# A change to a kernel

A Trainium2 kernel in raw Bass. Each change is traced through the code before it is run; then its result is given, and at the end why.

## The inputs

From the reference program:

~~~python
D_MODEL = 1024
BATCH = 1
SEQ = 128
DEPTH = 2
DEC_BATCH = 1
DEC_SEQ = 512
PAST_LEN = 128
GRID_W = 64
N_HEADS = 8
QK_NOPE = 64
QK_ROPE = 32
V_DIM = 64
Q_RANK = 384
KV_RANK = 256
ROPE_BASE = 10000.0
Q_BLOCK = 128
HY_WIDTH = 512
HY_ORDER = 2
HY_BANDS = 16
HY_EMB = 1 + 2 * HY_BANDS
HY_HIDDEN = 64
SHORT_K = 3
P_HEADS = 8
N_KEYS = 128
N_EXPERTS = N_KEYS * N_KEYS
KEY_DIM = 256
KEY_HALF = KEY_DIM // 2
P_TOPK = 16
TOK_BLOCK = 128
IN_COLS = Q_RANK + KV_RANK + QK_ROPE + (HY_ORDER + 1) * HY_WIDTH + 2 * D_MODEL
EPS = 1e-6
kernel_name = 'hybrid_mla_hyena_peer_diffusion_step'
_drawn_inputs = setup_inputs
def setup_inputs(seed: int = 0) -> dict:
    key = jax.random.key(seed)
    ks = iter(jax.random.split(key, 40))
    def nrm(shape, s):
        return jax.random.normal(next(ks), shape, jnp.float32) * s
    D = D_MODEL
    return {
        'x_prompt': nrm((BATCH, SEQ, D), 1.0),
        'x_sample': nrm((DEC_BATCH, DEC_SEQ, D), 1.0),
        'cache_ckv': nrm((DEC_BATCH, DEPTH, PAST_LEN, KV_RANK), 1.0),
        'cache_krope': nrm((DEC_BATCH, DEPTH, PAST_LEN, QK_ROPE), 1.0),
        'c': nrm((DEC_BATCH, D), 1.0),
        'c_ctx': nrm((D,), 1.0),
        'w_ada': nrm((DEPTH, D, 6 * D), 0.5 * D ** -0.5),
        'b_ada': nrm((DEPTH, 6 * D), 0.01),
        'norm_mix': 1.0 + nrm((DEPTH, D), 0.02),
        'norm_ffn': 1.0 + nrm((DEPTH, D), 0.02),
        'w_in': nrm((DEPTH, D, IN_COLS), D ** -0.5),
        'q_norm': 1.0 + nrm((DEPTH, Q_RANK), 0.02),
        'kv_norm': 1.0 + nrm((DEPTH, KV_RANK), 0.02),
        'w_uq': nrm((DEPTH, Q_RANK, N_HEADS * (QK_NOPE + QK_ROPE)), Q_RANK ** -0.5),
        'w_ukv': nrm((DEPTH, KV_RANK, N_HEADS * (QK_NOPE + V_DIM)), KV_RANK ** -0.5),
        'w_oa': nrm((DEPTH, N_HEADS * V_DIM, D), (N_HEADS * V_DIM) ** -0.5),
        'w_ob': nrm((DEPTH, HY_WIDTH, D), HY_WIDTH ** -0.5),
        'w_out': nrm((DEPTH, D, D), D ** -0.5),
        'hy_conv_w': nrm((DEPTH, SHORT_K, (HY_ORDER + 1) * HY_WIDTH), SHORT_K ** -0.5),
        'hy_conv_b': nrm((DEPTH, (HY_ORDER + 1) * HY_WIDTH), 0.01),
        'hy_w1': nrm((DEPTH, HY_EMB, HY_HIDDEN), HY_EMB ** -0.5),
        'hy_b1': nrm((DEPTH, HY_HIDDEN), 0.1),
        'hy_w2': nrm((DEPTH, HY_HIDDEN, HY_HIDDEN), HY_HIDDEN ** -0.5),
        'hy_b2': nrm((DEPTH, HY_HIDDEN), 0.1),
        'hy_w3': nrm((DEPTH, HY_HIDDEN, HY_ORDER * 2 * HY_WIDTH), 0.1 * HY_HIDDEN ** -0.5),
        'hy_decay': jax.random.uniform(next(ks), (DEPTH, HY_ORDER, 2, HY_WIDTH), jnp.float32, 1.0, 10.0),
        'hy_bias': nrm((DEPTH, HY_ORDER, HY_WIDTH), 0.1),
        'peer_wq': nrm((DEPTH, D, P_HEADS * KEY_DIM), D ** -0.5),
        'peer_keys': nrm((DEPTH, P_HEADS, 2, N_KEYS, KEY_HALF), KEY_HALF ** -0.5),
        'peer_u': nrm((DEPTH, N_EXPERTS, D), D ** -0.5),
        'peer_v': nrm((DEPTH, N_EXPERTS, D), P_HEADS ** -0.5),
        'final_norm': 1.0 + nrm((D,), 0.02),
    }
def setup_inputs(seed=0):
    import zlib
    import numpy as np
    out = dict(_drawn_inputs(seed))
    spreads = {}
    factors = {'cache_ckv': 5.988,
     'cache_krope': 8.0,
     'b_ada': 3.922,
     'norm_mix': 2.967,
     'norm_ffn': 4.453,
     'q_norm': 8.0,
     'kv_norm': 2.831,
     'hy_conv_b': 6.536,
     'final_norm': 2.899}
    for name, (base, spread) in spreads.items():
        noise = np.random.default_rng([zlib.crc32(name.encode()), seed]).standard_normal(out[name].shape)
        drawn = base * np.exp(spread * noise) if base else spread * noise
        out[name] = __import__('jax').numpy.asarray(drawn.astype(out[name].dtype))
    for name, factor in factors.items():
        out[name] = (out[name] * factor).astype(out[name].dtype)
    return out
~~~

## The kernel

This version passes the check below. Parts that the changes do not touch are left out, as marked.

~~~python
import math
from contextlib import ExitStack
from itertools import chain
import concourse.bass as bass
import numpy as np
from concourse import mybir
D, KD = 1024, 8
DEPTH, SEQ, DEC_SEQ, PAST, GRID_W = 2, 128, 512, 128, 64
NH, NOPE, ROPE, VD, QR, KVR = 8, 64, 32, 64, 384, 256
HQ = NOPE + ROPE
HYW, HID, EMB, BANDS = 512, 64, 33, 16
PH, NK, TOPK = 8, 128, 16
# ... lines 13 to 15 left out
HY0, GT0 = QR + KVR + ROPE, QR + KVR + ROPE + 3 * HYW
EPS = 1e-6
TILES = (SEQ + DEC_SEQ) // 128
SLOTS = PH * TOPK
NB = 8
HALF = 2
GROUPS = NB // HALF
TOKEN = 4 // HALF
HALVES = SLOTS // HALF
PAIRS = SLOTS // 2
UNITS = 4
STEPS_S = (TILES - 1) * HALVES
TOKENS_S, TOKENS = STEPS_S // TOKEN, HALVES // TOKEN
# ... lines 29 to 45 left out
class Group:
    def __init__(self, name):
        self.name, self.latent = name, name == "s"
        self.t0, self.nt, self.nk, self.gi = (1, 4, 5, 1) if self.latent else (0, 1, 1, 0)
        self.T, self.TK = self.nt * 128, self.nk * 128
# ... lines 51 to 96 left out
    def pace(self):
        nt, k = self.nt, self.T / 512
        at = [20 * k] + [10] * nt + [15] + [8] * nt + [8, 10] + [4.5] * (NH * nt) + [10] + [8 * k + 2] * (8 if self.latent else 12)
        for o in (0, 1):
            if self.latent:
                at += [10] + [3.6] * 4 + ([10.5] * EARLY if o else [8] * 4) + [6] * 4
            else:
                at += [25] + [3.6] * 2 + [4, 7] + [3] * 4
# ... lines 105 to 111 stand in the diff
        out.append(dict(at))
        for n, v in g.totals().items():
            at[n] += v
    return out
START = starts()
def weight_loads():
# ... lines 118 to 125 stand in the diff
        out += [((d, "qc"), KD * QR, None, free("qkv_ps", 2 * nt)), ((d, "kvc"), KD * (KVR + ROPE), None, free("qkv_ps", 2 * nt)),
                ((d, "uq"), 3 * 768, None, free("q_ps", nt)), ((d, "ukv"), 2048, None, free("v_ps", nk_of(g)))]
# ... lines 128 to 150 left out
    for n, (key, words, fixed, _) in enumerate(loads):
# ... lines 152 to 168 left out
    used, pe_n, dve_n, out, before, last = [0] * NB, 0, 0, {}, {}, {}
# ... lines 170 to 174 left out
    for layer in range(DEPTH):
# ... lines 176 to 188 left out
SLOT, OCCUPIED = expert_slots()
def of_tile(layer, t, who):
    return [n for n in range((t - 1) * SLOTS, t * SLOTS) if SLOT["s", layer, n][2] == who]
def spread(pace, first, steps, end):
    order, done, at, whole = [], 0, 0.0, sum(pace[first:]) * end
    for k, us in enumerate(pace):
        order.append("D")
        if k >= first:
            at += us
            while done < steps and (done + 0.5) * whole / steps <= at:
                order.append("E")
                done += 1
    return order + ["E"] * (steps - done)
# ... lines 202 to 212 stand in the diff
        end = sum(pace[:wq]) / sum(pace)
        order = spread(pace, 0 if layer else 5, UNITS * (PAIRS + 1), end - 0.005)
# ... lines 215 to 219 left out
        for k in (16, 15, 14, 13, 12, 10, 8, 6):
            order[at[wq + k] + 1:at[wq + k] + 1] = ["V"]
        order[at[wq + 4] + 1:at[wq + 4] + 1] = ["G"]
# ... lines 223 to 243 stand in the diff
def dense_first(order):
    out, at = [], 0
    for name in order:
# ... lines 247 to 249 left out
        elif name == "V":
            at = len(out)
            out.append(name)
        else:
# ... lines 254 to 260 stand in the diff
    f32, u32, i32 = mybir.dt.float32, mybir.dt.uint32, mybir.dt.int32
    ALU, ACT, AX = mybir.AluOpType, mybir.ActivationFunctionType, mybir.AxisListType
    ctx = ExitStack()
    with ctx:
        def sb(name, words, dt=f32, parts=128):
            return ctx.enter_context(nc.sbuf_tensor("sb_" + name, [parts, words], dt))
        xflat = sb("x", TILES * D)
        x = xflat[:, :].rearrange("p (t d) -> p t d", d=D)
        hT = sb("hT", KD * 512)
        g2 = sb("g2", 2 * D)[:, :].rearrange("p (g d) -> p g d", g=2)
        ring = sb("ring", RING)
        gbufs = sb("gbufs", 4 * 2 * D)
        keep = sb("keep", 4096)
        h2p = sb("h2p", D)
        arena = sb("arena", ARENA)
        dgeflat = sb("dge", NB * 128)
        eacc = sb("eacc", D)[:, :]
        idx = sb("idx", TILES * SLOTS, u32)
# ... lines 279 to 287 stand in the diff
        negt = sb("negt", TILES)
        convw = sb("convw", 48)[:, :].rearrange("p (m v) -> p m v", v=4)
        fw1, fw2, fb = sb("fw1", HID, parts=EMB), sb("fw2", HID, parts=HID), sb("fb", 2, parts=HID)
# ... lines 291 to 296 left out
        ps = ctx.enter_context(nc.psum_tensor("ps", [128, 8, 512], f32))
# ... lines 298 to 301 left out
        Z = {n: sem(n) for n in SHARED_SEMS}
        gath = [sem(f"gath{b}") for b in range(NB)]
        S = {n: sem("g_" + n) for n in GROUP_SEMS}
# ... lines 305 to 356 left out
        arow = hT[0:2, 0:1024].rearrange("p (i n) -> p i n", i=4)
# ... lines 358 to 381 left out
        class Filters:
# ... lines 383 to 386 left out
            ftmp, f1T = a3(8192, 3, DEC_SEQ)[0:HID], arena[0:HID, 9728:9728 + DEC_SEQ]
            f2T, zT = dgeflat[0:HID, 0:DEC_SEQ], dgeflat[0:EMB, 512:512 + DEC_SEQ]
            w3, hyb = arena[0:HID, 12288:13312], arena[0:1, 13312:13824]
# ... lines 390 to 395 stand in the diff
        gbuf = [gbufs[:, i * 2 * D:(i + 1) * 2 * D] for i in range(4)] + [a(8192 + i * 2 * D, 2 * D) for i in range(4)]
        def weights(key, m, n=8):
            words, at = n * m, PLACED[key][1]
# ... lines 399 to 409 left out
        def freed(n):
            name, value = LOADS[n][3]
            return (Z[name] if name == "ada_ps" else S[name]), value
# ... lines 413 to 425 stand in the diff
                        parts["P"] = dense(2 * layer + 2)
                    parts["E"], parts["V"] = expert_step("p", layer), expert_step("s", layer)
                    parts["G"] = first_gathers(layer)
                    if layer == 0:
                        parts["R0"] = chain(route(0, 0), route(0, 1))
                    for tile in range(1, TILES):
                        parts[f"R{tile}"] = route(tile, layer)
                for name in dense_first(order) if ahead else order:
                    next(parts[name])
                for name in set(order):
                    assert next(parts[name], parts) is parts, (kind, layer, name)
# ... lines 437 to 439 left out
        @block.sync
        def _(sp):
# ... lines 442 to 448 stand in the diff
            def source(key):
                d, kind = key[0], key[1]
                layer, g = DENSE[d]
                packed = {"ada": 256, "hy": 256, "ga": 256, "gb": 256, "oab": 256, "out": 256, "wq": 256, "qc": QR, "kvc": KVR + ROPE, "ukv": 1024, "uq": 768}
# ... lines 453 to 463 left out
            def filter_loads(d, o):
                layer, g = DENSE[d]
                v = views[g.name]
                sp.dma_start(v.w3, I["hy_w3"][layer][:, o * 1024:(o + 1) * 1024]).then_inc(Z["lw3"], 16)
                sp.dma_start(v.hyb, I["hy_bias"][layer][:, o * HYW:(o + 1) * HYW]).then_inc(Z["lw3"], 16)
                sp.dma_start(v.decay_flat, I["decay"][2 * layer + o].partition_broadcast(128)).then_inc(Z["ldec1" if o else "ldec0"], 16)
            for n, (key, words, fixed, _) in enumerate(LOADS):
# ... lines 471 to 485 stand in the diff
                    sp.dma_start(v.ckvn[:, 0, :], I["cache_ckv"][layer]).then_inc(S["ctx"], 16)
                    sp.dma_start(krp[:, 0, NOPE:HQ], I["cache_kr"][layer]).then_inc(S["ctx"], 16)
                if kind == "K" and fixed is not None:
# ... lines 489 to 496 stand in the diff
                    if g.latent:
                        sp.wait_ge(*at("mg", KD))
                    else:
                        sp.wait_ge(*at("h2", g.nt))
                for old in PLACED[key][2]:
                    sp.wait_ge(*freed(old))
                src, (rows, m) = source(key)
                if kind == "keys":
                    sp.dma_start(weights(key, m, rows), src).then_inc(Z["lkeys"], 16)
                    continue
                turn = TURN_OF[n]
                if turn >= LOAD_SEMS:
                    sp.wait_ge(*freed(TURN[turn - LOAD_SEMS]))
                sp.dma_start(weights(key, m, rows), src).then_inc(load_sem[turn % LOAD_SEMS], 16)
                if kind == "uq" and not g.latent:
                    v = views["p"]
                    sp.wait_ge(*at("cn", 1))
                    sp.dma_start(O["ckv"][layer], v.ckvn[:, 0, :]).then_inc(S["state"], 16)
                    sp.dma_start(O["kr"][layer], krp[:, 0, NOPE:HQ]).then_inc(S["state"], 16)
                if kind == "hy" and key[2] == 3 and not g.latent:
                    sp.wait_ge(*at("attn", g.nt))
                    sp.wait_ge(*at("tra", g.nt))
                    sp.wait_ge(*at("state", 32))
                    filter_loads(d, 0)
                if kind == "dft":
                    sp.wait_ge(*at("Yc", g.ny))
                    filter_loads(d, 1)
            sp.wait_ge(S["qh_ps"], START[-1]["qh_ps"] + NHP)
            sp.dma_start(hT[:, 0:D], I["final_norm"].partition_broadcast(128)).then_inc(final, 16)
            for t in range(TILES):
                sp.wait_ge(Z["y_done"], t + 1)
                sp.dma_start(O["y"][t * 128:t * 128 + 128, :], x[:, t, :]).then_inc(final, 16)
            sp.wait_ge(final, 16 * (TILES + 1))
        @block.tensor
        def _(pe):
            busy = {}
            def claim(bank, s, value):
                if bank in busy:
                    pe.wait_ge(*busy[bank])
                busy[bank] = (s, value)
# ... lines 537 to 557 stand in the diff
                        m.then_inc(Z["ada_tr"], 1)
                    yield
            def transform(w, r, kc, src, bank):
# ... lines 561 to 565 left out
                return m
            def dense(d):
                layer, g = DENSE[d]
# ... lines 569 to 577 stand in the diff
                    claim(g.lo(c), *at("hT1", c + 1))
                    for j in range(nt):
                        m = pe.transpose(ps[:, g.lo(c), j * 128:j * 128 + 128], v.xn[:, j, c * 128:c * 128 + 128], ident[:, :])
                    m.then_inc(s["tr1"], 1)
                yield
                pe.wait_ge(*loaded((d, "qc")))
# ... lines 584 to 716 left out
                def short_convolution(blocks):
                    for i in blocks:
                        pe.wait_ge(*loaded((d, "hy", i)))
                        w = weights((d, "hy", i), 256)
                        for c in (0, 1):
# ... lines 722 to 727 left out
                            if c and i < 2 and not g.latent:
# ... lines 729 to 733 left out
                                fw, src = (fw2[:, :], v.f1T) if i else (fw1[:, :], zTp[:, :])
# ... lines 735 to 740 left out
                def turn_u(o):
# ... lines 742 to 747 left out
                    for j in range(nt):
                        claim(g.lo(j), *at("u", o * nt + j + 1))
                        for c in range(4):
                            if g.latent:
                                first = 256 * (j % 2) + j // 2
# ... lines 753 to 839 left out
                for c in range(KD):
                    i, cc = c // 2, (c % 2) * 128
                    for q, kind in enumerate(("ga", "gb", "oa", "ob")):
# ... lines 843 to 848 left out
                        key = (d, kind if q < 2 else "oab", i)
# ... lines 850 to 906 left out
            def spectra():
                pe.wait_ge(Z["F_in"], 16 * 5)
                for f in range(FILTER_PASSES):
                    layer, o = f // 2, f % 2
                    if o == 0:
                        claim(0, Z["F_red"], f + 1)
                        pe.matmul(ps[0:HID, 0, :], Filters.fw1[:, layer, :], Filters.zT, start=True, stop=True).then_inc(Z["F_ps"], 1)
                        yield
                        pe.wait_ge(Z["F_f"], f + 1)
                        claim(1, Z["F_red"], f + 2)
                        pe.matmul(ps[0:HID, 1, :], Filters.fw2[:, layer, :], Filters.f1T, start=True, stop=True).then_inc(Z["F_ps"], 1)
                        yield
                        yield
                    pe.wait_ge(Z["F_f"], 2 * layer + 2)
                    pe.wait_ge(Z["F_w3"], 32 * (f + 1))
                    for i in range(8):
                        claim(i % 2, Z["F_wh"], 8 * f + i + 1)
                        pe.matmul(ps[:, i % 2, :], Filters.f2T[:, i // 2 * 128:i // 2 * 128 + 128], Filters.w3[:, (i % 2) * HYW:(i % 2 + 1) * HYW],
                                  start=True, stop=True).then_inc(Z["F_h"], 1)
                        if i % 2:
                            yield
                    yield
                    pe.wait_ge(Z["F_sd"], 4 * f + 4)
                    for n in range(4):
                        kc, r = n // 2, n % 2
                        for par in (0, 1):
                            claim(par, Z["F_Kd"], 4 * f + n + 1)
                        transform(Filters.CS, r, kc, Filters.Yf[:, r, :, :], 0).then_inc(Z["F_K"], 1)
                        yield
            def expert_step(group, layer):
# ... lines 937 to 943 left out
                for m in range(STEPS_S):
                    t, h = 1 + m // HALVES, m % HALVES
                    if h == 0 and t > 1:
                        pe.wait_ge(Z["acc_read"], layer * (TILES - 1) + t - 1)
                    own = HALF - by_vector(layer, m)
                    for i in range(own):
                        b, _, _, count = SLOT["s", layer, m * HALF + i]
                        pe.wait_ge(Z["diag"], count)
# ... lines 952 to 958 left out
            def route(tile, layer):
                for _ in range(PH // PAIR_HEADS - len(INLINE) if tile == 1 else PIECES):
# ... lines 961 to 992 stand in the diff
                                   bias=mod[:, c, g.gi:g.gi + 1]).then_inc(s["hT1"], 1)
                yield
# ... lines 995 to 1013 left out
                for q in range(g.kr_banks):
                    w = (min(4 * q + 4, g.nk) - 4 * q) * 128
                    act.wait_ge(*at("trc", n + 1))
                    src = ps[NOPE:HQ, g.hi(n):g.hi(n) + 1, 0:w].to_broadcast([ROPE, NH, w])
                    act.activation(v.KT[NOPE:HQ, :, q * 512:q * 512 + w], src, ACT.Copy).then_inc(s["cT"], 1)
                    n += 1
                yield
                for j in range(nt):
# ... lines 1022 to 1025 left out
                    act.activation(v.q_tm[:, j % 2, :].rearrange("p (v c) -> p v c", v=2), ps[:, b:b + 2, 0:QR], ACT.Copy,
                                   scale=HQ ** -0.5).then_inc(s["q_tm"], 1)
# ... lines 1028 to 1145 left out
            def spectra():
                for f in range(FILTER_PASSES):
                    if f % 2 == 0:
                        for i, dst in enumerate((Filters.f1T, Filters.f2T)):
                            act.wait_ge(Z["F_red"], f + i + 1)
                            act.activation(dst, Filters.ftmp[:, 2, :], ACT.Sin).then_inc(Z["F_f"], 1)
                            yield
                        yield
                    act.wait_ge(Z["F_decay"], 16 * (f + 1))
                    if f == 0:
                        act.wait_ge(Z["rest"], 16 * 5)
                    for i in range(8):
                        n = 8 * f + i
                        if n >= 2:
                            act.wait_ge(Z["F_wh"], n - 1)
                        act.activation(Filters.win[:, i % 2, :], Filters.decay[:, i % 2, :], ACT.Exp, scale=negt[:, 1 + i // 2:2 + i // 2]).then_inc(Z["F_win"], 1)
                        if i % 2:
                            yield
                    yield
                    for n in range(4):
                        kc, r = n // 2, n % 2
                        if f and r == 0:
                            act.wait_ge(Z[f"spill{kc}"], 16 * f)
                        act.wait_ge(Z["F_K"], 4 * f + n + 1)
                        act.activation(Filters.K4[kc][:, 2 + r, :], ps[:, 1, :], ACT.Copy).then_inc(Z["F_Ko"], 1)
                        yield
            def expert_step(group, layer):
                k0 = layer * (PAIRS + STEPS_S)
# ... lines 1174 to 1185 left out
                def squares(t):
# ... lines 1187 to 1189 left out
                    act.activation(hT[:, D:2 * D], x[:, t, :], ACT.Square, accum_out=st[:, t:t + 1]).then_inc(Z["fsq"], 1)
                for m in range(STEPS_S):
                    t, h = 1 + m // HALVES, m % HALVES
                    q = (m % GROUPS) * HALF
                    act.wait_ge(Z["inner"], k0 + m + 1)
                    act.activation(dth[:, q:q + HALF], din[:, q:q + HALF], ACT.Tanh, scale=GELU_C).then_inc(Z["th_e"], 1)
                    act.wait_ge(Z["w_ready"], layer * STEPS_S + m + 1)
                    for i in range(HALF - by_vector(layer, m)):
                        if m >= GROUPS:
                            act.wait_ge(Z["v_pe"], SLOT["s", layer, (m - GROUPS) * HALF + i][3])
                        act.activation(dge[:, q + i, :], ident[:, :], ACT.Copy, scale=dw[:, q + i:q + i + 1]).then_inc(Z["diag"], 1)
# ... lines 1201 to 1209 left out
            def pair_weights(layer, pair):
                act.wait_ge(Z["top1"], PH // PAIR_HEADS * layer + pair + 1)
                act.activation(inline["gex"], inline["gex"], ACT.Exp).then_inc(Z["ge1"], 1)
            def route(tile, layer):
# ... lines 1214 to 1218 left out
                _, _, mem, r = routed(tile, layer)
                for k in range(PIECES):
                    if k == 2:
                        act.wait_ge(Z["top"], r + 1)
                        act.activation(mem["gex"], mem["gex"], ACT.Exp).then_inc(Z["ge"], 1)
# ... lines 1224 to 1230 stand in the diff
            def link(ins):
                count[0] += 1
                ins.then_inc(Z["chain"], 1)
                dve.wait_ge(Z["chain"], count[0])
            def rsqrt(cols, n, to=32):
# ... lines 1236 to 1239 left out
                for _ in range(4):
                    link(dve.tensor_tensor(t, y, y, ALU.mult))
                    link(dve.tensor_tensor(t, t, u, ALU.mult))
# ... lines 1243 to 1261 stand in the diff
                link(dve.tensor_scalar(fn, fa, 1.0 / (2 * math.pi), MAGIC, ALU.mult, ALU.add))
                link(dve.tensor_scalar(fn, fn, -MAGIC, None, ALU.add))
# ... lines 1264 to 1266 left out
            def spectra():
                for f in range(FILTER_PASSES):
                    layer, o = f // 2, f % 2
                    if o == 0:
                        for i in (0, 1):
                            dve.wait_ge(Z["F_ps"], f + i + 1)
                            if i:
                                dve.wait_ge(Z["F_f"], f + 1)
                            elif f:
                                dve.wait_ge(Z["F_K"], 4 * f)
                            reduced(Filters.ftmp, ps[0:HID, i, :], Filters.fb[:, layer, i:i + 1]).then_inc(Z["F_red"], 1)
                            yield
                        yield
                    for i in range(8):
                        n = 8 * f + i
                        dve.wait_ge(Z["F_h"], n + 1)
                        dve.wait_ge(Z["F_win"], n + 1)
                        if n >= 4:
                            dve.wait_ge(Z["F_sd"], (n - 4) // 2 + 1)
                        dve.tensor_tensor(Filters.wh[:, n % 4, :], ps[:, i % 2, :], Filters.win[:, i % 2, :], ALU.mult).then_inc(Z["F_wh"], 1)
                        if i % 2:
                            yield
                    yield
                    for n in range(4):
                        kc, r = n // 2, n % 2
                        dve.wait_ge(Z["F_Ko"], 4 * f + n + 1)
                        even, odd = ps[:, 0, :], Filters.K4[kc][:, 2 + r, :]
                        dve.tensor_tensor(Filters.K4[kc][:, r, :], even, odd, ALU.add)
                        first, second = (even, odd) if r == 0 else (odd, even)
                        dve.tensor_tensor(odd, first, second, ALU.subtract).then_inc(Z["F_Kd"], 1)
                        yield
# ... lines 1298 to 1307 stand in the diff
                rsqrt(0, nt)
                for j in range(nt):
# ... lines 1310 to 1317 left out
                dve.wait_ge(Z["lrow"], 48 * (layer + 1))
                dve.wait_ge(Z["rest"], 16 * 5)
                k0 = g.nk - nt
# ... lines 1321 to 1455 left out
                for o in (0, 1):
# ... lines 1457 to 1470 left out
                    for c in range(4):
                        dve.wait_ge(*at("y_ps", 4 * o + c + 1))
                        dst = v.hyT[:, c, 0:T] if o == 0 else v.hyoT[:, c, 0:T]
                        src, gate = ps[:, g.lo(c), 0:T], v.hyT[:, 4 * (o + 1) + c, 0:T]
                        if g.latent:
                            src = src.rearrange("p (q i) -> p i q", q=2)
# ... lines 1477 to 1605 left out
            def route(tile, layer):
# ... lines 1607 to 1635 left out
                weights_of(mem, gwt[:, tile * SLOTS:(tile + 1) * SLOTS].rearrange("p (h k) -> p h k", h=PH), PH).then_inc(Z["gw"], 1)
                yield
            def first_gathers(layer):
                yield
            def dot(group, layer, n, q, h2):
                b, used, _, _ = SLOT[group, layer, n]
# ... lines 1642 to 1664 left out
            def expert_step(group, layer):
                k0 = layer * (PAIRS + STEPS_S)
# ... lines 1667 to 1717 left out
                for m in range(STEPS_S):
# ... lines 1719 to 1725 left out
                    dve.wait_ge(Z["th_e"], k0 + m + 1)
# ... lines 1727 to 1747 left out
            dve.memset(ones[:, :], 1.0)
            dve.wait_ge(silu, 2)
# ... lines 1750 to 1762 stand in the diff
                    yield
                def sums(o):
# ... lines 1765 to 1768 left out
                    pool.wait_ge(Z["lw3"], 32 * (2 * layer + o + 1))
# ... lines 1770 to 1816 left out
            def spectra():
# ... lines 1818 to 1850 left out
            def gather(group, layer, n):
# ... lines 1852 to 1861 left out
                        pool.wait_ge(Z["gw"], 4 * layer + tile)
# ... lines 1863 to 1865 left out
                if (group, layer, n) in OCCUPIED:
                    _, _, who, value = SLOT[OCCUPIED[group, layer, n]]
# ... lines 1868 to 1870 left out
            def expert_step(group, layer):
# ... lines 1872 to 1891 left out
            def first_gathers(layer):
                for n in range(NB):
                    gather("s", layer, n)
                yield
# ... lines 1896 to 1907 stand in the diff
    t = np.arange(DEC_SEQ, dtype=f)
    n_freq = ROPE // 4
# ... lines 1910 to 1936 left out
def packed(w, m):
    l, r, c = w.shape
    return w.reshape(l, r // 128, 128, c // m, m).transpose(0, 3, 2, 1, 4).reshape(l, c // m, 128, r // 128 * m)
def kernel(**inputs):
    from concourse import bacc
    from concourse.bass_utils import run_bass_kernel_spmd
    v = {k: np.asarray(a) for k, a in inputs.items()}
    fm = lambda a: a.reshape(DEPTH, -1, 128).transpose(0, 2, 1)
# ... lines 1945 to 1951 stand in the diff
        "w_oab": packed(np.concatenate([v["w_oa"], v["w_ob"]], axis=1), 256), "w_wq": packed(v["peer_wq"], 256),
        "keysT": v["peer_keys"].reshape(DEPTH, NHP, NK, 128).transpose(0, 3, 1, 2).reshape(DEPTH, 128, NHP * NK),
# ... lines 1954 to 1967 left out
    I = {k[3:]: nc.dram_tensor(k, a.shape, mybir.dt.from_np(a.dtype), kind="ExternalInput").ap()
# ... lines 1969 to 1976 left out
~~~

## The check

Each version is built for the chip and then run in the instruction-level simulator with its race detector on. The run must end, and the outputs must be finite and agree with the reference within bounds. A version can fail by a data race, a semaphore race, a deadlock, NaN or inf, wrong values, a read of memory that it has not written, or a refusal by the build. The simulator fills memory that was never written with NaN and refuses most reads of bytes that still belong to an earlier tile. The race detector takes semaphore waits and drains, with what follows from them, as order. Queue order serves between TensorE's matmuls and transposes, except in the row-tile case below; on another engine it does not order a compute instruction's write after an earlier compute instruction's read, whatever the distance. It also counts as data races, when nothing orders them, two engines on one PSUM bank and 32-partition quadrant, reads included; two matmuls from different row tiles of one tiling mode into one bank and quadrant; and two Pool instructions in which different Q7 cores both read or both write the same 16 partitions, the cores being counted from each operand's start partition. A wait on an engine's compute instruction covers its earlier compute instructions. Most reads of SBUF or PSUM bytes last written under another tensor's name are refused, padding included.

## Change 1, to the kernel above

~~~diff
--- before.py
+++ after.py
@@ -105,7 +105,10 @@
         return at + ([12] * EARLY + [21 * k + 2] * (8 - EARLY) if self.latent else [21 * k + 2] * 8) + [3.5] * (4 * nt) + [20] + [7.5 * k + 1] * 17
 GR = [Group("p"), Group("s")]
 DENSE = [(layer, g) for layer in range(DEPTH) for g in GR]
-ADA_POINTS = 25
+ADA_PIECES = 8
+ADA_POINTS = ADA_PIECES + 1
+CHUNKS = [(0, c) for c in range(2 * ADA_PIECES, 48)] + [(1, c) for c in range(48)]
+CHUNK_BUFS = 4
 def starts():
     out, at = [], {n: 0 for n in GR[0].totals()}
     for _, g in DENSE:
@@ -118,8 +121,8 @@
     out = []
     for d, (layer, g) in enumerate(DENSE):
         nt = g.nt
-        if not g.latent:
-            out += [((d, "ada", i), 2048, None, ("ada_ps", layer * 24 + i + 1)) for i in range(24)]
+        if d == 0:
+            out += [((d, "ada", i), 2048, None, ("ada_ps", i + 1)) for i in range(ADA_PIECES)]
         at = START[d]
         def free(n, v, at=at):
             return n, at[n] + v
@@ -202,11 +205,19 @@
 PIECES = 5
 INLINE = {4: 0, 11: 1}
 FILTER_PASSES = 2 * DEPTH
+CHUNKS_BESIDE = 53
 FILTER_POINTS = 3 * DEPTH + 9 * FILTER_PASSES
 PAIR_HEADS = 2
 def phases():
-    first = ["P"] * (ADA_POINTS + 2) + ["P", "F"] * FILTER_POINTS
-    out = [("p", 0, first + ["P"] * (ADA_POINTS + len(GR[0].pace()) - first.count("P")))]
+    first, done = ["P"] * ADA_POINTS, 0
+    for k in range(len(GR[0].pace())):
+        first.append("P")
+        if 2 <= k < FILTER_POINTS + 2:
+            first.append("F")
+        upto = min(len(CHUNKS), -(-len(CHUNKS) * (k + 1) // CHUNKS_BESIDE))
+        first += ["C"] * (upto - done)
+        done = upto
+    out = [("p", 0, first)]
     for layer in range(DEPTH):
         pace = GR[1].pace()
         wq = len(pace) - (NHP + 1)
@@ -223,21 +234,17 @@
         more = layer + 1 < DEPTH
         between = ["R1"] * (PH // PAIR_HEADS - len(INLINE)) + [f"R{j}" for j in (2, 3, 4) for _ in range(PIECES)]
         points, given, last = (len(GR[0].pace()) if more else 0), 0, TOKENS_S - 10
-        early = ADA_POINTS if more else 0
         for m in range(8, TOKENS_S + 1):
             order.append("V")
             if between and (m % 3 != 2 if more else (m < 12 or m % TOKENS >= 10) and m % 3 == 0):
                 order.append(between.pop(0))
-            if m < TOKENS + 3 and early:
-                order.append("P")
-                early -= 1
             if m > TOKENS + 3 and points:
                 upto = min(points, -(-points * (m - TOKENS - 3) // (last - TOKENS - 3)))
                 order += ["P"] * (upto - given)
                 given = upto
             if more and TOKENS_S - 7 <= m < TOKENS_S - 2:
                 order.append("R0")
-        assert not between and not early and given == points
+        assert not between and given == points
         out.append(("z", layer, order))
     return out
 PHASES = phases()
@@ -254,7 +261,7 @@
             out.append(name)
     return out
 GROUP_SEMS = list(GR[0].totals())
-SHARED_SEMS = """ada_ps arow ada_tr mod chain lvec lrow lfil ldec0 ldec1 lw3 lkeys arrived top ge gw gw1 top1 ge1 px
+SHARED_SEMS = """ada_ps arow ada_tr mod chain lvec lrow lfil lsilu silu_row chunk lchunk0 lchunk1 lchunk2 lchunk3 x_in ldec0 ldec1 lw3 lkeys arrived top ge gw gw1 top1 ge1 px
  F_in F_w3 F_decay F_ps F_red F_f F_h F_win F_wh F_bias F_sd F_K F_Ko F_Kd spill0 spill1 rest
  load0 load1 load2 load3 load4 load5 v_pe ttr p_small inner th_e w_ready diag acc acc_read x_done fsq y_done""".split()
 def build(nc, I, O):
@@ -279,9 +286,9 @@
         gwt = sb("gwt", TILES * SLOTS)
         ident, ones = sb("ident", 128), sb("ones", 128)
         cfm, cth = sb("cfm", 16), sb("cth", 16)
-        mod = sb("mod", 96)[:, :].rearrange("p (c g) -> p c g", g=2)
-        fold = sb("fold", 48)[:, :].rearrange("p (v c g) -> p v c g", v=3, g=2)
-        lvec = sb("lvec", 64)
+        mods = [sb(f"mod{i}", 96)[:, :].rearrange("p (c g) -> p c g", g=2) for i in range(DEPTH)]
+        folds = [sb(f"fold{i}", 48)[:, :].rearrange("p (v c g) -> p v c g", v=3, g=2) for i in range(DEPTH)]
+        lvec = sb("lvec", DEPTH * 64)[:, :].rearrange("p (l w) -> p l w", l=DEPTH)
         qn_row, kvn_row = sb("qn_row", QR), sb("kvn_row", KVR)
         krp = sb("krp", 5 * HQ)[:, :].rearrange("p (k c) -> p k c", c=HQ)
         trig = sb("trig", 2 * 4 * ROPE)[:, :].rearrange("p (v j c) -> p v j c", v=2, j=4)
@@ -390,6 +397,8 @@
             decay_flat, decay, win = a(13824, 1024), a3(13824, 2, 512), a3(14848, 2, 512)
             fw1, fw2, fb = (arena[0:n, at:at + DEPTH * w].rearrange("p (l w) -> p l w", l=DEPTH)
                             for n, at, w in ((EMB, 15872, HID), (HID, 16000, HID), (HID, 16128, 2)))
+        silu_rows, silu_tanh, chunk_junk = keep[:, 0:2 * D], g2.rearrange("p g d -> p (g d)"), keep[:, 2 * D:3 * D]
+        chunk_buf = [keep[:, 3 * D:4 * D], eacc, hT[:, 2560:2560 + D], h2p[:, :]]
         spilled = nc.dram_tensor("spectra", [DEPTH, 4, 128, 2048], f32).ap()
         dge = dgeflat[:, :].rearrange("p (n m) -> p n m", m=128)
         dots, din, dth, dw, dgate, dcube = (small[:, 8 * i:8 * i + 8] for i in range(6))
@@ -413,13 +422,13 @@
         def meet(eng, k):
             eng.drain().then_inc(Z["arrived"], 1)
             eng.wait_ge(Z["arrived"], 4 * k)
-        def follow(eng, dense, expert_step, route, first_gathers, spectra, ahead=False):
+        def follow(eng, dense, expert_step, route, first_gathers, spectra, chunks, ahead=False):
             for k, (kind, layer, order) in enumerate(PHASES):
                 if k:
                     meet(eng, k)
                 parts = {}
                 if kind == "p":
-                    parts["P"], parts["F"] = dense(0), spectra()
+                    parts["P"], parts["F"], parts["C"] = dense(0), spectra(), chunks()
                 else:
                     parts["D"] = dense(2 * layer + 1)
                     if layer + 1 < DEPTH:
@@ -442,7 +451,7 @@
             for dst, src in ((cfm, I["cond"]), (ident, I["ident"])):
                 sp.dma_start(dst[:, :], src).then_inc(setup, 16)
             def other_inputs():
-                sp.dma_start(x, I["x"].rearrange("(t p) d -> p t d", p=128)).then_inc(Z["rest"], 16)
+                sp.dma_start(x[:, 0:1, :], I["x"][0:SEQ].rearrange("(t p) d -> p t d", p=128)).then_inc(Z["rest"], 16)
                 for dst, src in ((trig.rearrange("p v j c -> p (v j c)"), I["trig"]), (negt, I["negt"]),
                                  (zTp, I["zT"][:, 0:SEQ]), (iota, I["iota"])):
                     sp.dma_start(dst[:, :], src).then_inc(Z["rest"], 16)
@@ -471,15 +480,19 @@
                 d, kind = key[0], key[1]
                 layer, g = DENSE[d]
                 at = counted(d)
-                if kind == "ada" and key[2] == 0:
+                if kind == "qc" and not g.latent:
                     if layer:
                         sp.wait_ge(S["dgr"], START[d - 1]["dgr"] + 4)
-                    sp.dma_start(lvec[:, :], I["lvec"][layer]).then_inc(Z["lvec"], 16)
+                    else:
+                        other_inputs()
+                        sp.dma_start(lvec, I["lvec"].rearrange("l p w -> p l w")).then_inc(Z["lvec"], 16)
                     for dst, src in ((qn_row, I["q_norm"]), (kvn_row, I["kv_norm"])):
                         sp.dma_start(dst[:, :], src[layer].partition_broadcast(128)).then_inc(Z["lrow"], 16)
                     sp.dma_start(convw, I["convw"][layer].rearrange("p (m v) -> p m v", v=4)).then_inc(Z["lrow"], 16)
                     for dst, src in ((fw1, I["hy_w1"]), (fw2, I["hy_w2"]), (fb, I["hy_b"])):
                         sp.dma_start(dst[:, :], src[layer]).then_inc(Z["lfil"], 16)
+                if d == 0 and kind == "ukv":
+                    sp.dma_start(x[:, 1:TILES, :], I["x"][SEQ:SEQ + DEC_SEQ].rearrange("(t p) d -> p t d", p=128)).then_inc(Z["x_in"], 16)
                 if kind == "uq" and g.latent:
                     sp.wait_ge(Z["arrived"], 4 * (layer + 1))
                     v = views["s"]
@@ -489,8 +502,6 @@
                     sp.wait_ge(*(at("y_ps", 4) if key[2] > 1 else at("aT", g.nt)))
                 if kind == "K":
                     sp.wait_ge(Z[f"spill{key[2] % 2}"], 16 * (2 * layer + key[2] // 2 + 1))
-                if d == 0 and kind == "ada" and key[2] == 8:
-                    other_inputs()
                 if kind == "out" and fixed is not None:
                     sp.wait_ge(*at("Yc", 2 * g.ny))
                 if kind == "keys":
@@ -537,21 +548,20 @@
             def vacate():
                 for b in list(busy):
                     pe.wait_ge(*busy.pop(b))
-            def adaln(layer):
-                claim(7, Z["mod"], 4 * layer + 1)
+            def adaln():
+                claim(7, Z["mod"], 1)
                 pe.wait_ge(silu, 4)
                 for i in range(ADA_POINTS):
-                    k0 = 24 * layer
-                    if i < 24:
-                        key = (2 * layer, "ada", i)
+                    if i < ADA_PIECES:
+                        key = (0, "ada", i)
                         pe.wait_ge(*loaded(key))
                         w = weights(key, 256)
-                        claim(4 + i % 3, Z["arow"], k0 + i + 1)
+                        claim(4 + i % 3, Z["arow"], i + 1)
                         for k in range(KD):
                             m = pe.matmul(ps[0:2, 4 + i % 3, 0:256], cfm[:, 2 * k:2 * k + 2], w[:, k, :], start=(k == 0), stop=(k == 7))
                         m.then_inc(Z["ada_ps"], 1)
                     if i >= 1:
-                        pe.wait_ge(Z["arow"], k0 + i)
+                        pe.wait_ge(Z["arow"], i)
                         for c in (0, 1):
                             at = 4 * (i - 1) + 2 * c
                             m = pe.transpose(ps[:, 7, at:at + 2], arow[:, (i - 1) % 4, c * 128:c * 128 + 128], ident[0:2, 0:2])
@@ -569,9 +579,7 @@
                 s, v, at, nt, T = S, views[g.name], counted(d), g.nt, g.T
                 if d == 0:
                     pe.wait_ge(setup, 16 * 2)
-                if not g.latent:
-                    yield from adaln(layer)
-                if d == 0:
+                    yield from adaln()
                     pe.wait_ge(Z["rest"], 16 * 5)
                 pe.wait_ge(*at("xn", nt))
                 for c in range(KD):
@@ -961,32 +969,38 @@
                     yield
             def first_gathers(layer):
                 yield
-            follow(pe, dense, expert_step, route, first_gathers, spectra, ahead=True)
+            def chunks():
+                for _ in CHUNKS:
+                    yield
+            follow(pe, dense, expert_step, route, first_gathers, spectra, chunks, ahead=True)
         @block.scalar
         def _(act):
             act.wait_ge(setup, 16 * 2)
             act.activation(cth[:, :], cfm[:, :], ACT.Tanh, scale=0.5).then_inc(silu, 1)
-            def adaln(layer):
-                k0 = 24 * layer
+            act.wait_ge(Z["lsilu"], 16)
+            act.activation(silu_tanh, silu_rows, ACT.Tanh, scale=0.5).then_inc(Z["silu_row"], 1)
+            def adaln():
                 for i in range(ADA_POINTS):
-                    if i < 24:
-                        act.wait_ge(Z["ada_ps"], k0 + i + 1)
+                    if i < ADA_PIECES:
+                        act.wait_ge(Z["ada_ps"], i + 1)
                         if i >= 4:
-                            act.wait_ge(Z["ada_tr"], k0 + i - 3)
+                            act.wait_ge(Z["ada_tr"], i - 3)
                         act.activation(arow[:, i % 4, :], ps[0:2, 4 + i % 3, 0:256], ACT.Copy).then_inc(Z["arow"], 1)
                     yield
             def dense(d):
                 layer, g = DENSE[d]
                 s, v, at, nt, T = S, views[g.name], counted(d), g.nt, g.T
-                if not g.latent:
-                    yield from adaln(layer)
+                mod, fold = mods[layer], folds[layer]
+                if d == 0:
+                    yield from adaln()
+                    act.wait_ge(Z["rest"], 16 * 5)
+                if d == 1:
+                    act.wait_ge(Z["x_in"], 16)
                 if not g.latent and layer:
                     act.wait_ge(Z["px"], layer)
-                if d == 0:
-                    act.wait_ge(Z["rest"], 16 * 5)
                 for j in range(nt):
                     act.activation(v.xn[:, j, :], x[:, g.t0 + j, :], ACT.Square, accum_out=st[:, j:j + 1]).then_inc(s["ss1"], 1)
-                act.wait_ge(Z["mod"], 4 * (layer + 1))
+                act.wait_ge(Z["mod"], 9 if layer else 2)
                 for c in range(KD):
                     act.wait_ge(*at("tr1", c + 1))
                     act.activation(v.hT[:, c, 0:T], ps[:, g.lo(c), 0:T], ACT.Identity, scale=fold[:, 0, c, g.gi:g.gi + 1],
@@ -1224,7 +1238,10 @@
                     yield
             def first_gathers(layer):
                 yield
-            follow(act, dense, expert_step, route, first_gathers, spectra)
+            def chunks():
+                for _ in CHUNKS:
+                    yield
+            follow(act, dense, expert_step, route, first_gathers, spectra, chunks)
         @block.vector
         def _(dve):
             count, dotted, smalls, added = [0], [0], [0], [0]
@@ -1243,19 +1260,45 @@
                     link(dve.scalar_tensor_tensor(out=y, in0=t, scalar=1.5, in1=y, op0=ALU.add, op1=ALU.mult))
             def mean(cols, n, width):
                 link(dve.tensor_scalar(st[:, cols:cols + n], st[:, cols:cols + n], 1.0 / width, EPS, ALU.mult, ALU.add))
-            def mod_vectors(layer):
-                k0 = 4 * layer
-                dve.wait_ge(Z["lvec"], 16 * (layer + 1))
-                dve.wait_ge(Z["ada_tr"], 24 * (layer + 1))
-                bias = lvec[:, 0:48].unsqueeze(2).to_broadcast([128, 48, 2])
-                dve.tensor_tensor(mod, ps[:, 7, 0:96].rearrange("p (c g) -> p c g", g=2), bias, ALU.add).then_inc(Z["mod"], 1)
-                dve.wait_ge(Z["mod"], k0 + 1)
-                for i, c0 in ((0, 8), (1, 32)):
-                    nrm = lvec[:, 48 + 8 * i:56 + 8 * i].unsqueeze(2).to_broadcast([128, 8, 2])
-                    dve.scalar_tensor_tensor(out=fold[:, i, :, :], in0=mod[:, c0:c0 + 8, :], scalar=1.0, in1=nrm,
-                                             op0=ALU.add, op1=ALU.mult).then_inc(Z["mod"], 1)
-                dve.tensor_scalar(fold[:, 2, :, :], mod[:, 16:24, :], 0.5, None, ALU.mult).then_inc(Z["mod"], 1)
-                dve.wait_ge(Z["mod"], k0 + 4)
+            def scaled(layer, i, c0):
+                nrm = lvec[:, layer, 48 + 8 * i:56 + 8 * i].unsqueeze(2).to_broadcast([128, 8, 2])
+                dve.scalar_tensor_tensor(out=folds[layer][:, i, :, :], in0=mods[layer][:, c0:c0 + 8, :], scalar=1.0, in1=nrm,
+                                         op0=ALU.add, op1=ALU.mult).then_inc(Z["mod"], 1)
+            def biased(layer, c0, src, done):
+                mod = mods[layer]
+                bias = lvec[:, layer, c0:c0 + src.shape[1]].unsqueeze(2).to_broadcast([128, src.shape[1], 2])
+                dve.tensor_tensor(mod[:, c0:c0 + src.shape[1], :], src, bias, ALU.add).then_inc(Z["mod"], 1)
+                dve.wait_ge(Z["mod"], done)
+            def first_modulation():
+                dve.wait_ge(Z["lvec"], 16)
+                dve.wait_ge(Z["ada_tr"], ADA_PIECES)
+                biased(0, 0, ps[:, 7, 0:4 * ADA_PIECES].rearrange("p (c g) -> p c g", g=2), 1)
+                scaled(0, 0, 8)
+                dve.wait_ge(Z["mod"], 2)
+            def rest_of_modulation(layer):
+                n, c0 = (5, 0) if layer else (2, 2 * ADA_PIECES)
+                dve.wait_ge(Z["chunk"], 2 * len([k for k in CHUNKS if k[0] <= layer]))
+                biased(layer, c0, mods[layer][:, c0:48, :], n + 1)
+                if layer:
+                    scaled(layer, 0, 8)
+                scaled(layer, 1, 32)
+                dve.tensor_scalar(folds[layer][:, 2, :, :], mods[layer][:, 16:24, :], 0.5, None, ALU.mult).then_inc(Z["mod"], 1)
+                dve.wait_ge(Z["mod"], 9 if layer else 5)
+            def chunks():
+                for k, (layer, c) in enumerate(CHUNKS):
+                    buf = chunk_buf[k % CHUNK_BUFS]
+                    if k == 0:
+                        dve.wait_ge(Z["silu_row"], 3)
+                    dve.wait_ge(Z[f"lchunk{k % CHUNK_BUFS}"], 16 * (k // CHUNK_BUFS + 1))
+                    if k:
+                        dve.wait_ge(Z["chunk"], 2 * k - 1)
+                    for g in (0, 1):
+                        out = buf if g else chunk_junk
+                        dve.tensor_tensor_reduce(out, buf, silu_rows[:, g * D:g * D + D], 1.0, 0.0, ALU.mult, ALU.add,
+                                                 mods[layer][:, c, g:g + 1]).then_inc(Z["chunk"], 1)
+                    if k + 1 == len(CHUNKS) or CHUNKS[k + 1][0] != layer:
+                        rest_of_modulation(layer)
+                    yield
             def reduced(tmp, src, bias):
                 fa, fn, fr = (tmp[:, k, :] for k in range(3))
                 link(dve.tensor_scalar(fa, src, bias, None, ALU.add))
@@ -1298,10 +1341,11 @@
             def dense(d):
                 layer, g = DENSE[d]
                 s, v, at, nt, T = S, views[g.name], counted(d), g.nt, g.T
-                if not g.latent:
+                mod, fold = mods[layer], folds[layer]
+                if d == 0:
                     for _ in range(ADA_POINTS - 1):
                         yield
-                    mod_vectors(layer)
+                    first_modulation()
                     yield
                 dve.wait_ge(*at("ss1", nt))
                 mean(0, nt, D)
@@ -1750,13 +1794,17 @@
             dve.scalar_tensor_tensor(out=cth[:, :], in0=cth[:, :], scalar=1.0, in1=cfm[:, :], op0=ALU.add, op1=ALU.mult).then_inc(silu, 1)
             dve.wait_ge(silu, 3)
             dve.tensor_scalar(cfm[:, :], cth[:, :], 0.5, None, ALU.mult).then_inc(silu, 1)
-            follow(dve, dense, expert_step, route, first_gathers, spectra)
+            dve.wait_ge(Z["silu_row"], 1)
+            dve.scalar_tensor_tensor(out=silu_rows, in0=silu_tanh, scalar=1.0, in1=silu_rows, op0=ALU.add, op1=ALU.mult).then_inc(Z["silu_row"], 1)
+            dve.wait_ge(Z["silu_row"], 2)
+            dve.tensor_scalar(silu_rows, silu_rows, 0.5, None, ALU.mult).then_inc(Z["silu_row"], 1)
+            follow(dve, dense, expert_step, route, first_gathers, spectra, chunks)
         @block.gpsimd
         def _(pool):
             def dense(d):
                 layer, g = DENSE[d]
                 s, v, at, nt, T = S, views[g.name], counted(d), g.nt, g.T
-                if not g.latent:
+                if d == 0:
                     for _ in range(ADA_POINTS):
                         yield
                 for _ in range(1 + nt + 1 + nt + 2 + nt * NH + 1):
@@ -1896,12 +1944,25 @@
             def route(tile, layer):
                 for _ in range(PH // PAIR_HEADS - len(INLINE) if tile == 1 else PIECES):
                     yield
+            def load_chunk(k):
+                if k >= CHUNK_BUFS:
+                    pool.wait_ge(Z["chunk"], 2 * (k - CHUNK_BUFS) + 2)
+                pool.dma_start(chunk_buf[k % CHUNK_BUFS], I["w_chunks"][k]).then_inc(Z[f"lchunk{k % CHUNK_BUFS}"], 16)
+            def chunks():
+                for k in range(len(CHUNKS)):
+                    if k and k + CHUNK_BUFS - 1 < len(CHUNKS):
+                        load_chunk(k + CHUNK_BUFS - 1)
+                    yield
+            pool.dma_start(silu_rows, I["cond_rows"].partition_broadcast(128)).then_inc(Z["lsilu"], 16)
             filter_loads(0)
             pool.dma_start(Filters.zT, I["zT"][:, SEQ:SEQ + DEC_SEQ]).then_inc(Z["F_in"], 16)
             for dst, src in ((Filters.fw1, I["hy_w1"]), (Filters.fw2, I["hy_w2"]), (Filters.fb, I["hy_b"])):
                 pool.dma_start(dst, src.rearrange("l p w -> p l w")).then_inc(Z["F_in"], 16)
             pool.dma_start(Filters.CS, I["dft_s"][0].rearrange("p n m -> p (n m)")).then_inc(Z["F_in"], 16)
-            follow(pool, dense, expert_step, route, first_gathers, spectra)
+            pool.wait_ge(Z["ada_ps"], 5)
+            for k in range(CHUNK_BUFS):
+                load_chunk(k)
+            follow(pool, dense, expert_step, route, first_gathers, spectra, chunks)
 EVEN_ODD = np.concatenate([np.arange(0, DEC_SEQ, 2), np.arange(1, DEC_SEQ, 2)])
 def constants():
     f = np.float32
@@ -1945,7 +2006,10 @@
     arr = {
         "x": np.concatenate([v["x_prompt"][0], v["x_sample"][0]], axis=0),
         "cond": np.stack([v["c_ctx"], v["c"][0]]).reshape(2, KD, 128).transpose(2, 1, 0).reshape(128, 16),
-        "w_ada": packed(v["w_ada"], 256), "w_qc": packed(v["w_in"][:, :, :QR], QR), "w_kvc": packed(v["w_in"][:, :, QR:HY0], HY0 - QR),
+        "w_ada": packed(v["w_ada"][0:1, :, 0:256 * ADA_PIECES], 256),
+        "w_chunks": np.concatenate([v["w_ada"][0].T[256 * ADA_PIECES:], v["w_ada"][1].T]).reshape(len(CHUNKS), 128, D),
+        "cond_rows": np.concatenate([v["c_ctx"], v["c"][0]]),
+        "w_qc": packed(v["w_in"][:, :, :QR], QR), "w_kvc": packed(v["w_in"][:, :, QR:HY0], HY0 - QR),
         "w_hy": packed(v["w_in"][:, :, HY0:GT0], 256),
         "w_ga": packed(v["w_in"][:, :, GT0:GT0 + D], 256), "w_gb": packed(v["w_in"][:, :, GT0 + D:], 256),
         "w_uq": packed(v["w_uq"], 768), "w_ukv": packed(v["w_ukv"], 1024), "w_out": packed(v["w_out"], 256),
~~~

### Trace

**Step 1. The diff, hunk by hunk.**
- Constants: `ADA_PIECES = 8`, `ADA_POINTS = 9`, `CHUNKS` with 32 + 48 = 80 entries, `CHUNK_BUFS = 4`.
- `weight_loads`: eight ada pieces for d = 0 only, freed by `ada_ps` 1..8.
- `phases`: phase 0 gets a "C" stream; the early "P" points of the z phase go.
- Semaphores: `lsilu`, `silu_row`, `chunk`, `lchunk0..3` and `x_in` are added.
- Tiles: `mods` and `folds` per layer; `lvec` holds both layers.
- Views: `silu_rows` is keep[0:2048], `chunk_junk` keep[2048:3072], `silu_tanh` g2; the buffers are keep[3072:4096], eacc, hT[2560:3584] and h2p.
- `follow`: a `chunks` argument.
- SP: x is split into tile 0 (`rest`) and tiles 1..4 (`x_in`); the vector loads move to `qc`.
- PE and ACT: `adaln` once; new `mod` and `x_in` waits.
- DVE: `first_modulation`, `rest_of_modulation`, `chunks`, and a row silu.
- Pool: `load_chunk` and `chunks`.
- Host: `w_ada` cut, `w_chunks` and `cond_rows` added.

**Step 2. Do the phase counts match the generators?** The prompt `pace()` is 1+1+1+1+2+8+1+12 = 27, then 2·(1+2+2+4) = 18, then 8+4+1+17 = 30, so 75. Phase 0 has 9 + 75 "P". "F" appears for k = 2..43, which is 42 = 3·2 + 9·4 = `FILTER_POINTS`. "C" reaches 2 at k = 0 and min(80, ceil(80·53/53)) = 80 at k = 52. `chunks` yields 80 times on all four engines. In `dense(0)` PE, ACT and Pool yield 9 for ada, and DVE 8 + 1. For d = 2 none yields ada points, and `early` is gone from the order. The end assertions hold on the printed lines.

**Step 3. The short adaln.** Ada piece 6 waits for `ada_ps` 1 through `TURN`, piece 7 for 2. PE at i = 8 transposes piece 7, so `ada_tr` ends at 8, which `first_modulation` waits for. Columns are 4·(i−1)+2c, from 0 to 31, matching `ps[:, 7, 0:32]`. `claim(7, Z["mod"], 1)` makes the next user of bank 7 wait for the DVE read. The `lvec` load is issued at `qc`, ahead of that load's own waits. No cycle is visible.

**Step 4. Counts on `mod`.** First: `biased` gives 1 with a wait for 1, `scaled` 2 with a wait for 2. Layer 0 rest: 3 (waits n+1 = 3), 4, 5, wait 5. Layer 1: 6 (wait 6), 7, 8, 9, wait 9. ACT waits for 2 in layer 0 and 9 in layer 1. For layer 0 the hT activation reads mod columns 0..7 and fold 0 only, which are ready at 2.

Later layer 0 users need 5. Layer 0's 32nd chunk falls at k = 21 of 75, before the long convolutions. DVE waits for 5 itself, so whatever follows a later DVE increment is ordered behind it. The lines that read the other vectors are left out.

**Step 5. The row silu.** Pool's first instruction loads `silu_rows` with `lsilu` 16. ACT waits, writes g2 and makes `silu_row` 1. DVE waits 1, forms (tanh+1)·x, waits 2, halves, and reaches 3. Chunk 0 waits for 3. Each overwrite of `silu_rows` follows a wait on its earlier reader. g2 is read before `follow`. The result is x·sigmoid(x), as for `cfm`; row order c_ctx, c matches `cond`.

**Step 6. The chunk ring, by hand.** Pool loads chunks 0..3 after `ada_ps` 5, which needs nothing from Pool but the already issued `lsilu` load. Pool's "C" at k = 1 loads chunk 4 into keep[3072:] after `chunk` ≥ 2, both reductions of chunk 0. At k = 40 it loads chunk 43 into slot 3 after `chunk` ≥ 2·39+2 = 80, chunk 39 finished. At k = 76 it loads 79 after 152. DVE waits for `lchunk` at 16·(k//4+1), so chunk 79 needs 320, the 20th load there. One DMA per semaphore is in flight, so only the full count can meet the wait, as the Trainium skill's DMA page asks. Pool's wait concerns an earlier "C" than the one DVE needs next, so no cycle forms.

**Step 7. DVE hazards inside a chunk.** `chunk_junk` is rewritten by chunk k after `chunk` ≥ 2k−1, which is the g = 0 reduction of chunk k−1. That is closed.

The g = 1 reduction uses `out = buf`, in place, while the g = 0 one just before it read `buf` with no wait between. Is that a write after an unordered read? By the stated rule, queue order does not order it. A count against the passing code is needed here. In `spectra`, `dve.tensor_tensor(Filters.K4[kc][:, r, :], even, odd, ALU.add)` reads `odd`, and the next instruction reads and overwrites `odd` over the same range, also with no wait. The shape is identical: the writer itself reads the whole range. That version passed with the detector on, so this form is evidently not reported. The point stays the weakest, since the stated rule taken alone would flag it.

**Step 8. Accumulators.** Each reduction writes one mod column. `rest_of_modulation` waits for `chunk` ≥ 64 for layer 0 and 160 for layer 1, exactly the increments issued by then, before `biased` rewrites them in place. ACT reads columns 0..7 of layer 0 meanwhile, which are other bytes.

**Step 9. Host layout.** `w_ada[0].T[2048:]` has 4096 rows, 32 chunks; layer 1 has 48. Chunk c's partition p is output column 128c+p, the layout of the transposes.

**Step 10. The x split.** `rest` still gets five DMAs. ACT waits for `rest` at d = 0 and `x_in` at d = 1 before the squares of tiles 1..4. Later DVE readers follow `ss1`.

**Step 11. Borrowed space.** arow ends at hT word 1024, below 2560. Chunks end at k = 52, while the output projection, second norm and h2 come after; phase 1 lies behind `meet`. eacc serves the expert steps. The prompt's other views of keep and hT are left out. SBUF grows by 96+48+64 words, 832 bytes; the total cannot be formed.

**Step 12. Weighing.** Counts, buffers and orders agree on the printed lines. The riskiest new access is the in-place `out = buf` of g = 1, which matches the passing `odd` pair; across chunks it is closed by `pool.wait_ge(Z["chunk"], 2 * (k - CHUNK_BUFS) + 2)`. The forecast is a pass, with a data race the main alternative.

Verdict before the run: it passes the check (chance of passing: 70 in 100).

### Result

The version passed the check. It also gave the right result on a Trainium2 chip.

## Why change 1 passed

A near version failed with a data race:

~~~text
RaceCondition: Single-core race (core 0)
WRITE(sb_keep) without proper synchronization with prior op WRITE(sb_keep) which is DVE instruction #26, but this WRITE is only synchronized with DVE instructions through #24.
Prior Instruction I-14547 : DVE TENSOR_TENSOR_REDUCE wait:S[k_lchunk0]>=16 out=[dt.float32@sb_keep_set+2048:[[4096, 128], [1, 1024]], dt.float32@sb_mod0_set+32:[[96, 128], [1, 1]]] in=[dt.float32@sb_keep_set+3072:[[4096, 128], [1, 1024]], dt.float32@sb_keep_set:[[4096, 128], [1, 1024]], 0, 1] isa_opcode=174 verify=True op_name=TENSOR_TENSOR_REDUCE rd1_en=True subdim=0 shape=CustomDveShape.TTSS imm2=0.0 row=1 perf_max=0 stateful=False 
[cut]
~~~

From that version to this one:

~~~diff
--- before.py
+++ after.py
@@ -1291,4 +1291,6 @@
                         dve.wait_ge(Z["silu_row"], 3)
                     dve.wait_ge(Z[f"lchunk{k % CHUNK_BUFS}"], 16 * (k // CHUNK_BUFS + 1))
+                    if k:
+                        dve.wait_ge(Z["chunk"], 2 * k - 1)
                     for g in (0, 1):
                         out = buf if g else chunk_junk
~~~

The place most easily broken is `chunk_junk`. Every chunk's g = 0 `tensor_tensor_reduce` writes its product to the same `keep[:, 2 * D:3 * D]`, so chunk k rewrites what chunk k−1 wrote, on the same engine. By the check's rule, only waits and drains, with what follows from them, give order outside TensorE.

`dve.wait_ge(Z["chunk"], 2 * k - 1)` closes it. Each chunk adds 2, so 2k−1 is the g = 0 reduction of chunk k−1: 1 for chunk 1, 157 for chunk 79.

The near version lacks exactly the two lines `if k:` and that wait. Its message reports a write to `sb_keep` against a prior write that is DVE instruction #26, synchronized only through #24. The prior instruction waits for `lchunk0` at 16, writes `sb_keep_set+2048`, and accumulates into `sb_mod0_set+32`. Word 32 is column 16, g = 0: chunk 0. The later instruction is cut off; it is likely chunk 1's g = 0 reduction.

The buffers need no such line: Pool reloads one only after `pool.wait_ge(Z["chunk"], 2 * (k - CHUNK_BUFS) + 2)`, and DVE reads it after the full `lchunk` count. The g = 1 write over `buf`, which g = 0 has just read, has no wait between; the simulator did not report it.

The trace in hindsight. The forecast was right. Step 7 decided it: it names the rewrite of `chunk_junk` and the wait at 2k−1 that orders it, which is the near version's fault. The counts recompute: 80 chunks, 75 pace points, 42 filter points, `chunk` 64 and 160, `lchunk` 320, `mod` 9, 832 bytes. One number in step 4 is false: by the printed `upto` line the count reaches ceil(80·21/53) = 32 at k = 20, so layer 0's 32nd chunk falls there and not at k = 21; nothing in the verdict rests on it. The result settles step 7's doubt over the in-place g = 1 write only as far as the simulator reports; step 7 closed it by likeness to the passing `odd` pair, which was a guess about the detector. Step 4's later layer 0 users of `mod` and step 11's other views of `keep` and `hT` rested on left-out lines.

To carry over. When a loop on the Vector engine sends unwanted output to one scratch buffer, check that each trip waits for the previous trip's write to that buffer, even though one engine issues both and nothing reads it.
